# A change to a kernel

A Trainium2 kernel in raw Bass. Each change is traced through the code before it is run; then its result is given, and at the end why.

## The inputs

From the reference program:

~~~python
D_MODEL = 1024
BATCH = 1
SEQ = 256
DEPTH = 2
DEC_BATCH = 8
DEC_SEQ = 4
PAST_LEN = 2048
PAGE_SIZE = 128
MIX_WIDTH = D_MODEL
CONV_WIDTH = MIX_WIDTH // 2
CONV_K = 3
DN_HEADS = 4
DN_HEAD_DIM = (MIX_WIDTH - CONV_WIDTH) // DN_HEADS
DN_WIDTH = DN_HEADS * DN_HEAD_DIM
DN_CONV_K = 4
DN_CHUNK = 64
D_FF = 2816
N_EXPERTS = 8
TOP_K = 2
D_EXPERT = D_FF // 2
N_DENSE = (DEPTH + 1) // 2
N_MOE = DEPTH // 2
DEEPNORM_ALPHA = (2.0 * DEPTH) ** 0.25
DEEPNORM_BETA = (8.0 * DEPTH) ** -0.25
LN_EPS = 1e-5
RMS_EPS = 1e-6
OFF_CB = 0
OFF_CC = OFF_CB + CONV_WIDTH
OFF_CH = OFF_CC + CONV_WIDTH
OFF_QKV = OFF_CH + CONV_WIDTH
OFF_Z = OFF_QKV + 3 * DN_WIDTH
OFF_BETA = OFF_Z + DN_WIDTH
OFF_A = OFF_BETA + DN_HEADS
P_TOTAL = OFF_A + DN_HEADS
kernel_name = 'hymba_conv_gdn_deepnorm_adaln_step'
F32 = jnp.float32
_drawn_inputs = setup_inputs
def setup_inputs(seed: int = 0) -> dict:
    key = jax.random.key(seed)
    ks = jax.random.split(key, 32)
    nrm = jax.random.normal
    d = D_MODEL
    dt = jnp.exp(jax.random.uniform(ks[10], (DEPTH, DN_HEADS), F32, np.log(1e-3), np.log(1e-1)))
    return {
        'x_prompt': nrm(ks[0], (BATCH, SEQ, d), F32),
        'x_sample': nrm(ks[1], (DEC_BATCH, DEC_SEQ, d), F32),
        'state_conv': nrm(ks[2], (DEPTH, DEC_BATCH, CONV_K - 1, CONV_WIDTH), F32),
        'state_dn_conv': nrm(ks[3], (DEPTH, DEC_BATCH, DN_CONV_K - 1, 3 * DN_WIDTH), F32),
        'state_dn': 0.1 * nrm(ks[4], (DEPTH, DEC_BATCH, DN_HEADS, DN_HEAD_DIM, DN_HEAD_DIM), F32),
        'c_prompt': nrm(ks[5], (BATCH, d), F32),
        'c_sample': nrm(ks[6], (DEC_BATCH, d), F32),
        'w_in': nrm(ks[7], (DEPTH, d, P_TOTAL), F32) * d ** -0.5,
        'conv_w': nrm(ks[8], (DEPTH, CONV_K, CONV_WIDTH), F32) * CONV_K ** -0.5,
        'dn_conv_w': nrm(ks[9], (DEPTH, DN_CONV_K, 3 * DN_WIDTH), F32) * DN_CONV_K ** -0.5,
        'a_log': jnp.log(jax.random.uniform(ks[11], (DEPTH, DN_HEADS), F32, 1.0, 16.0)),
        'dt_bias': dt + jnp.log(-jnp.expm1(-dt)),
        'dn_norm_w': 1.0 + 0.02 * nrm(ks[12], (DEPTH, DN_HEAD_DIM), F32),
        'w_out': nrm(ks[13], (DEPTH, MIX_WIDTH, d), F32) * MIX_WIDTH ** -0.5 * DEEPNORM_BETA,
        'w_ada': nrm(ks[14], (DEPTH, d, 6 * d), F32) * d ** -0.5 * 0.2,
        'b_ada': 0.02 * nrm(ks[15], (DEPTH, 6 * d), F32),
        'ln_g': 1.0 + 0.02 * nrm(ks[16], (DEPTH, 2, d), F32),
        'ln_b': 0.02 * nrm(ks[17], (DEPTH, 2, d), F32),
        'w_ff_gate': nrm(ks[18], (N_DENSE, d, D_FF), F32) * d ** -0.5,
        'w_ff_up': nrm(ks[19], (N_DENSE, d, D_FF), F32) * d ** -0.5,
        'w_ff_down': nrm(ks[20], (N_DENSE, D_FF, d), F32) * D_FF ** -0.5 * DEEPNORM_BETA,
        'w_router': nrm(ks[21], (N_MOE, d, N_EXPERTS), F32) * d ** -0.5,
        'b_router': 0.01 * nrm(ks[22], (N_MOE, N_EXPERTS), F32),
        'w_exp_gate': nrm(ks[23], (N_MOE, N_EXPERTS, d, D_EXPERT), F32) * d ** -0.5,
        'w_exp_up': nrm(ks[24], (N_MOE, N_EXPERTS, d, D_EXPERT), F32) * d ** -0.5,
        'w_exp_down': nrm(ks[25], (N_MOE, N_EXPERTS, D_EXPERT, d), F32) * D_EXPERT ** -0.5 * DEEPNORM_BETA,
    }
def setup_inputs(seed=0):
    import zlib
    import numpy as np
    out = dict(_drawn_inputs(seed))
    spreads = {}
    factors = {'dn_norm_w': 7.359, 'b_router': 4.078}
    for name, (base, spread) in spreads.items():
        noise = np.random.default_rng([zlib.crc32(name.encode()), seed]).standard_normal(out[name].shape)
        drawn = base * np.exp(spread * noise) if base else spread * noise
        out[name] = jnp.asarray(drawn.astype(out[name].dtype))
    for name, factor in factors.items():
        out[name] = (out[name] * factor).astype(out[name].dtype)
    return out
~~~

## The kernel

This version passes the check below. Parts that the changes do not touch are left out, as marked.

~~~python
from contextlib import ExitStack
import concourse.bass as bass
from concourse import mybir
F32 = mybir.dt.float32
F32R = mybir.dt.float32r
ALU = mybir.AluOpType
ACT = mybir.ActivationFunctionType
AX_X = mybir.AxisListType.X
P = 128
D = 1024
KT = D // P
NP_ = 256
# ... lines 13 to 48 left out
GRP = {'A': (2, 3, [0, 1, 2, 3]), 'B': (6, 7, [4, 5, 6, 7])}
# ... lines 50 to 64 left out
for _r in range(DENSE, NE):
    SLOT_OFF[_r] = sum(w_ for _, _, w_ in SLOTS)
# ... lines 67 to 78 left out
NSLOT = sum(w_ for _, _, w_ in SLOTS)
# ... lines 80 to 119 left out
XG = x_blocks()
# ... lines 121 to 131 left out
def steps_of():
# ... lines 133 to 137 left out
    def more_ada(n=1):
        for _ in range(n):
# ... lines 140 to 151 left out
    for l in range(DEPTH):
# ... lines 153 to 160 left out
        fill = [(m, t) for m in range(6, 14) for t in range(2)]
        def filler(n=1):
            for _ in range(n):
# ... lines 164 to 168 left out
        def solve(k, lev):
            s.append((k, l, lev, 'A'))
# ... lines 171 to 434 left out
def diagonal(grp):
    return [(GRP[grp][y], slice(32 * g, 32 * g + 32)) for y, g in enumerate((0, 1) if grp == 'A' else (2, 3))]
# ... lines 437 to 445 left out
def program(nc, ins, outs, steps=None):
    steps = STEPS if steps is None else steps
    with ExitStack() as ctx:
# ... lines 449 to 451 left out
        def S(name):
            if name not in sems:
                sems[name] = ctx.enter_context(nc.semaphore(name))
            return sems[name]
        bank = [ctx.enter_context(nc.psum_tensor(f"bank{i}", [P, 512], F32)) for i in range(8)]
# ... lines 457 to 473 left out
        ident = sb("ident", [P, P])
        ones = sb("ones", [P, P])
# ... lines 476 to 499 left out
        base = nc.sbuf_base
        base = (base + 63) // 64 * 64
# ... lines 502 to 570 left out
        X = nc.alloc_sbuf_tensor_at("X", [P, NU, P], F32, offset=hi_at)
# ... lines 572 to 696 left out
        def _(sp):
# ... lines 698 to 818 left out
        def _(pool):
# ... lines 820 to 829 left out
            then(pool.memset(ones[:, :], 1.0))
            then(pool.memset(cT[:, :, :], 0.0))
            then(pool.memset(ident[:, :], 0.0))
            keep(ident[:, :], [[-1, P]], 0, 1, ALU.not_equal, 1.0)
# ... lines 834 to 891 left out
        def _(pe):
            def fill(base, b, nth=1):
                if base[b] + nth - 1 > 0:
                    pe.wait_ge(read[b], base[b] + nth - 1)
# ... lines 896 to 907 left out
            def x_tiles(b, t, g, xh, xl, start=True, stop=True):
                _, _, kk, w_ = XG[g]
# ... lines 910 to 915 left out
            def slot_tiles(out, g, xh, xl, start, stop):
                _, _, kk, w_ = XG[g]
                wh = hi_x[g % XSPLIT][:, 0:kk * w_].rearrange("p (k n) -> p k n", k=kk)
                wl = lo_x[g % XRAW][:, 0:kk * w_].rearrange("p (k n) -> p k n", k=kk)
                for k in range(kk):
                    pe.matmul(out, xh[:, k, :], wh[:, k, :], start=start and k == 0, stop=False)
                    pe.matmul(out, xh[:, k, :], wl[:, k, :], start=False, stop=False)
                    mm = pe.matmul(out, xl[:, k, :], wh[:, k, :], start=False, stop=stop and k == kk - 1)
                return mm
            def rest_block(g):
                r, b, kk, w_ = XG[g]
                rs = r - DENSE
                i = TILES[r][1]
                n_ = SLOTS[i][2]
                pe.wait_ge(S(f"x_full{g % XRAW}"), 16 * (g // XRAW + 1))
                if g == REST[0]:
                    pe.wait_ge(S("gb_made"), DENSE)
                    pe.wait_ge(S("x_up_read"), DENSE * XCB)
                if b < SUP:
                    ci, up, half = b // 4, b // 2 % 2, b % 2
                    x_, to = UG[:, 4 * half:4 * half + 4, SLOTS[i][1]:SLOTS[i][1] + n_], 2 * up + 1
                    first, last = half == 0, half == 1
                    if first and up:
                        pe.wait_ge(S("rest_hf_made"), 3 * rs + ci)
                    elif first:
                        pe.wait_ge(S("rest_sg_made"), 3 * rs + ci)
                        if ci == 0:
                            pe.wait_ge(S("slot_hl_made"), 3 * rs)
                            pe.wait_ge(S("rest_hx_made"), 3 * rs)
                else:
                    h, q = DOWN[b - SUP]
                    x_, to = HRX[:, 4 * q:4 * q + kk, P:P + n_], (5 if h else 7)
                    first, last = q == 0, q == 2
                    pe.wait_ge(S("rest_hx_made"), 3 * rs + q + 1)
                    if first and h == 0:
                        pe.wait_ge(S("y_scaled"), DENSE * XDB)
                        pe.wait_ge(S("sc_read"), 4 * rs)
                    elif first:
                        pe.wait_ge(S("slot_hl_made"), 3 * rs + 2)
                w = x_raw(g).rearrange("p (k n) -> p k n", k=kk)
                for k in range(kk):
                    for q, (c0, c1) in enumerate(columns(i, w_)):
                        mm = pe.matmul(bank[to][n_ * q:n_ * q + n_, 0:c1 - c0], x_[:, k, :], w[:, k, c0:c1],
                                       start=first and k == 0, stop=last and k == kk - 1)
                mm.then_inc(S("rest_mm"), 1)
            def rest_due(g):
                if g + REST_AHEAD in REST:
                    rest_block(g + REST_AHEAD)
            def mean_part(d):
                return pe.matmul(bank[6][:, 0:N], ones[:, :], xT[:, d, :], start=(d == 0), stop=(d == KT - 1))
            def turn_past(l, base):
                pe.wait_ge(S("past_loaded"), 32 * (l + 1))
                fill(base, 6)
                for j in range(QT):
                    pe.transpose(bank[6][:, 24 * j:24 * j + 24], SIN[0:24, j * P:j * P + P], ident[0:24, 0:24])
                for j in range(CT):
# ... lines 972 to 977 stand in the diff
                    mm = pe.matmul(bank[7][32 * (d % 4):32 * (d % 4) + 32, 0:N], wba[:, l, d, :], UM[:, d, :],
                                   start=(d < 4), stop=(d >= 4))
                return mm
            def sum_rows(src):
                for h in range(H):
                    mm = pe.matmul(bank[2][32 * h:32 * h + 32, 0:N], ones[:, 0:32], src[:, h, :], start=True, stop=True)
                return mm
            def step(s, i, base):
                n, m, a = POS[i]
                k = s[0]
                l = s[1] if len(s) > 1 else 0
                if k == 'start':
                    pe.wait_ge(S("ident_made"), 1)
                    pe.wait_ge(S("x_loaded"), 48)
                    for d in range(KT):
                        for c in range(3):
                            rows = min(P, N - c * P)
                            mm = pe.transpose(bank[d][:, c * P:c * P + rows], XIN[0:rows, c, d * P:d * P + P],
                                              ident[0:rows, 0:rows])
                        mm.then_inc(full[d], 1)
                elif k == 'params':
                    pe.wait_ge(S("p_loaded"), 160)
                    fill(base, 0)
                    for c in range(3):
                        mm = pe.transpose(bank[0][:, c * P:c * P + P], PIN[:, c, :], ident[:, :])
                    mm.then_inc(full[0], 1)
                    fill(base, 1)
                    pe.matmul(bank[1][:, 0:16], ones[0:1, :], ROW[0:1, :], start=True, stop=True).then_inc(full[1], 1)
                    fill(base, 2)
                    pe.wait_ge(S("c_silu"), 1)
                    for d in range(KT):
                        mm = pe.transpose(bank[2][:, d * 9:d * 9 + 9], CSI[:, d * P:d * P + P], ident[0:9, 0:9])
                    mm.then_inc(full[2], 1)
                elif k == 'ada':
                    if a == 0:
                        pe.wait_ge(read[2], base[2])
                    c = s[2]
                    two = paired(l, c)
                    if c % (2 if two else 4) == 0:
                        fill(base, 4)
                    for half in range(2):
                        slot = (n + half) % RAW
                        pe.wait_ge(S(f"raw_full{slot}"), 16 * ((n + half) // RAW + 1))
                        if not two:
                            d = 2 * (c % 4) + half
                            for g in range(4):
                                mm = pe.matmul(bank[4][32 * g:32 * g + 32, :], cT[:, d, :], raw[:, slot, g * 512:g * 512 + 512],
                                               start=(d == 0), stop=(d == KT - 1))
                            mm.then_inc(S("ada_used"), 1)
                        elif half == 1:
                            for d in (0, 2):
                                for x in range(2):
                                    for y in range(2):
                                        at, w_ = 32 * (2 * x + y), raw[:, (n + x) % RAW, (d + y) * 512:(d + y) * 512 + 512]
                                        mm = pe.matmul(bank[4][at:at + 32, :], cT[:, c % 2 * 4 + d + y, :], w_,
# ... lines 1033 to 1042 left out
                elif k == 'adaT':
# ... lines 1044 to 1047 left out
                    for j in range(4):
                        if paired(l, s[2]):
                            mm = pe.matmul(bank[5][:, 18 * j:18 * j + 18], adas[:, j * P:j * P + P], sel2[:, :, :], start=True, stop=True)
                        else:
                            mm = pe.transpose(bank[5][:, j * P:j * P + P], adas[:, j * P:j * P + P], ident[:, :])
# ... lines 1053 to 1081 left out
                    j = THREE.index(s[1:])
                    fill(base, t)
                    pe.wait_ge(S("tile_split"), j + 1)
                    wh = home[HOMES[j]]
                    wl = lo_x[W_SLOT['pt', *s[1:3]]][:, :].rearrange("p (k n) -> p k n", k=KT)
                    for d in range(KT):
                        if s[2:] == FIRST3 and d % 4 == 0:
                            pe.wait_ge(S("u_low_made"), 2 * l + d // 4 + 1)
                        mm = mm3(bank[t][:, 0:N], wh[:, d, :], wl[:, d, t * P:t * P + P], UH2[d // 4][:, d % 4, :], UL[:, d, :],
                                 d == 0, d == KT - 1)
                    mm.then_inc(full[t], 1)
                elif k in ('pt', 'pa'):
                    t = s[3]
                    slot = W_SLOT['pt', *s[1:3]]
                    if t == 0:
                        pe.wait_ge(S(f"raw_full{slot}"), 16 * (W_TURN[s[:3]] + 1))
                    late = ('pa', *s[1:]) in STEPS
                    if k == 'pa' or not late:
                        fill(base, t)
                    w_ = raw[:, slot, :].rearrange("p (k n) -> p k n", k=KT)
                    for d in range(KT // 2 if k == 'pt' and late else 0, KT // 2 if k == 'pa' else KT):
                        mm = pe.matmul(bank[t][:, 0:N], w_[:, d, t * P:t * P + P], UM[:, d, :], start=(d == 0), stop=(d == KT - 1))
                    if k == 'pt':
                        mm.then_inc(full[t], 1)
                elif k == 'wo':
                    t = s[3]
                    x = W_SPLIT[s[:3]]
                    if t == 0:
                        pe.wait_ge(S("lo_made"), x + 1)
                    if (s[2], t) != (0, 1):
                        fill(base, t)
                    if s[2] > 0:
                        tiles(None, t, t, x, KT, WIH, WIL).then_inc(full[t], 1)
                    elif t == 0:
                        wh = hi[half_of(x)][:, :].rearrange("p (k n) -> p k n", k=KT)
                        wl = lo[half_of(x)][:, :].rearrange("p (k n) -> p k n", k=KT)
                        for ds in [W_LOW[0:6]] + [(d,) for d in W_LOW[6:]]:
                            for y in range(2):
                                if y == 1 and ds[0] == W_LOW[0]:
                                    fill(base, 1)
                                for d in ds:
                                    if y == 0:
                                        pe.wait_ge(S("w_split"), KT * l + W_LOW.index(d) + 1)
                                    mm = mm3(bank[y][:, 0:N], wh[:, d, y * P:y * P + P], wl[:, d, y * P:y * P + P],
                                             WIH[:, d, :], WIL[:, d, :], d == W_LOW[0], d == W_LOW[-1])
                                if ds[-1] == W_LOW[-1]:
                                    mm.then_inc(full[y], 1)
                    if s[2] == 3:
                        if t == 0:
                            fill(base, 6)
                        for d in (range(4), range(4, 6))[t]:
                            mean_part(d)
                elif k == 'ss':
                    pe.wait_ge(S("squared"), 2 * H * l + H * (1 if s[2] == 'k' else 2))
# ... lines 1136 to 1141 stand in the diff
                        fill(base, b)
                        pe.matmul(bank[b][:, 0:N], ones[32 * h:32 * h + 1, :], src[32 * h:32 * h + 1, 0, :], start=True,
                                  stop=True).then_inc(full[b], 1)
                elif k == 'gc':
                    pe.wait_ge(S("g_made"), l + 1)
                    fill(base, 2)
                    g = small[:, 64:64 + NU]
                    pe.matmul(bank[2][:, 0:8], tri[:, :], g[:, 0:8], start=True, stop=True)
                    pe.matmul(bank[2][:, 8:9], tri4[:, :], g[:, 8:9], start=True, stop=True)
                    pe.matmul(bank[2][:, 16:24], ones[:, :], g[:, 0:8], start=True, stop=True)
                    pe.matmul(bank[2][:, 24:25], blk4[:, :], g[:, 8:9], start=True, stop=True).then_inc(full[2], 1)
                    for b, u0, n_ in ((3, 0, 4), (6, 4, 4), (7, 8, 1)):
                        fill(base, b)
# ... lines 1155 to 1162 stand in the diff
                elif k == 'tokk' or k == 'tokv':
                    if k == 'tokk':
                        pe.wait_ge(S("k_normed"), l + 1)
                    else:
                        pe.wait_ge(S("v8_made"), l + 1)
                    t0 = H if k == 'tokk' else 2 * H
                    for q, b in enumerate((2, 3, 6) if k == 'tokk' else (7, 2, 3)):
                        fill(base, b)
                        for x, u in enumerate([4 * q + y for y in range(4)] if q < 2 else [8]):
                            src = KV8[:, 0 if k == 'tokk' else 1, :] if u == DEC else \
                                QKV[:, t0 + u // 2, (u % 2) * P:(u % 2) * P + P]
                            mm = pe.transpose(bank[b][:, x * P:x * P + P], src, ident[:, :])
# ... lines 1175 to 1180 stand in the diff
                    for q, b in enumerate((6, 7, 2) if k == 'att' else (3, 6, 7)):
                        fill(base, b)
                        for x, u in enumerate([4 * q + y for y in range(4)] if q < 2 else [8]):
                            t0 = 0 if k == 'att' else H
                            if u == DEC:
                                wk, xq = KV8[:, 0, :], QKV[:, t0:t0 + H, NP_:N]
                            else:
                                cols = slice((u % 2) * P, (u % 2) * P + P)
                                wk, xq = QKV[:, H + u // 2, cols], QKV[:, t0 + u // 2, cols]
                            mm = pe.matmul(bank[b][:, x * P:x * P + P], wk, xq, start=True, stop=True)
                        mm.then_inc(full[b], 1)
                elif k == 'mt':
                    pe.wait_ge(S("m_made"), l + 1)
                    for q, b in enumerate((2, 3, 6)):
                        fill(base, b)
                        for x, u in enumerate([4 * q + y for y in range(4)] if q < 2 else [8]):
                            mm = pe.transpose(bank[b][:, x * P:x * P + P], M[:, u, :], ident[:, :])
                        mm.then_inc(full[b], 1)
                elif k == 'X' and s[3] == 'C':
                    fill(base, 5)
                    pe.matmul(bank[5][:, 0:P], MT[:, DEC, :], Tm[:, DEC, :], start=True, stop=True).then_inc(full[5], 1)
                elif k == 'Y' and s[3] == 'C':
                    fill(base, 5)
                    pe.matmul(bank[5][:, 0:P], X[:, DEC, :], TTm[:, DEC, :], start=True, stop=True).then_inc(full[5], 1)
# ... lines 1205 to 1210 stand in the diff
                        fill(base, GRP[s[3]][1])
                        for u in range(DEC):
                            for b, v in diagonal(s[3]):
                                mm = pe.matmul(bank[b][v, 32 * u:32 * u + 32], MT[v, u, v], Tm[v, u, v], start=True, stop=True)
                                if u == DEC - 1:
                                    mm.then_inc(full[b], 1)
                    else:
                        if s[2] == 32:
                            for b in (2, 3, 6, 7):
                                fill(base, b)
                        for x, u in enumerate(us):
                            for to, up, down in corners(s[2]):
                                mm = pe.matmul(bank[GRP[s[3]][to]][down, x * s[2]:x * s[2] + s[2]], MT[up, u, down], Tm[up, u, up],
                                               start=True, stop=True)
                                if x == len(us) - 1:
                                    mm.then_inc(full[GRP[s[3]][to]], 1)
                elif k == 'Y' and s[2] >= 32:
                    us = GRP[s[3]][2]
                    for to in ((0, 1) if s[2] == 32 else (0,)):
                        pe.wait_ge(read[GRP[s[3]][to]], base[GRP[s[3]][to]])
                    for to in ((0, 1) if s[2] == 32 else (1,)):
                        fill(base, GRP[s[3]][to])
                    for x, u in enumerate(us):
                        v = slice(x * s[2], x * s[2] + s[2])
                        for to, up, down in corners(s[2]):
                            b = GRP[s[3]][to if s[2] == 32 else 1]
                            if s[2] == 32:
                                pe.matmul(bank[b][down, v], TTm[down, u, down], X[down, u, up], start=True, stop=True)
                            mm = pe.matmul(bank[b][up, v], X[down, u, up], TTm[down, u, down], start=True, stop=True)
# ... lines 1240 to 1245 stand in the diff
                        for b, v in diagonal(s[3]):
                            pe.matmul(bank[b][v, 32 * u:32 * u + 32], TTm[v, u, v], X[v, u, v], start=True, stop=True)
                            mm = pe.matmul(bank[b][v, 32 * (DEC + u):32 * (DEC + u) + 32], X[v, u, v], TTm[v, u, v], start=True, stop=True)
                            if u == DEC - 1:
                                mm.then_inc(full[b], 1)
                elif k == 'wt':
                    for b in (3, 7):
                        pe.wait_ge(read[b], base[b])
                    fill(base, 2)
                    for h in range(H):
                        mm = pe.matmul(bank[2][:, h * P:h * P + P], R[:, h, :], TTm[:, 2 * h + 1, :], start=True, stop=True)
                    mm.then_inc(full[2], 1)
                    fill(base, 3)
                    pe.matmul(bank[3][:, 0:P], R[:, 4, :], TTm[:, DEC, :], start=True, stop=True).then_inc(full[3], 1)
                    fill(base, 6)
                    for h in range(H):
                        mm = pe.matmul(bank[6][:, h * P:h * P + P], TTm[:, 2 * h, :], VB[:, 2 * h, :], start=True, stop=True)
                    mm.then_inc(full[6], 1)
                elif k == 'c0':
                    pe.wait_ge(read[6], base[6])
                    pe.wait_ge(S("mem_loaded"), 16 * (l + 1))
                    pe.wait_ge(S("qd_made"), l + 1)
                    fill(base, 7)
                    for h in range(H):
                        mm = pe.matmul(bank[7][:, h * P:h * P + P], V[:, 2 * h, :], ATT[:, 2 * h, :], start=True, stop=True)
                    mm.then_inc(full[7], 1)
                    fill(base, 2)
                    for h in range(H):
                        mm = pe.matmul(bank[2][:, h * P:h * P + P], KD[:, 2 * h, :], V[:, 2 * h, :], start=True, stop=True)
                    mm.then_inc(full[2], 1)
                    fill(base, 3)
                    pe.wait_ge(read[3], base[3])
                    for x, m_ in enumerate((WM, QM)):
                        for q in range(NSEQ):
                            for h in range(H):
                                w_ = m_[:, h, :, :].rearrange("p q r -> p (q r)")[:, 32 * q:32 * q + 32]
                                mm = pe.matmul(bank[3][32 * h:32 * h + 32, x * P:x * P + P], w_, SD[:, q, h, :],
                                               start=(x == 0 and q == 0), stop=(x == 1 and q == NSEQ - 1))
                    mm.then_inc(full[3], 1)
                elif k == 'c1':
                    pe.wait_ge(read[2], base[2])
                    fill(base, 6)
                    for h in range(H):
                        pe.matmul(bank[6][:, h * P:h * P + P], TTm[:, 2 * h + 1, :], VB[:, 2 * h + 1, :], start=True, stop=False)
                        mm = pe.matmul(bank[6][:, h * P:h * P + P], WT[:, h, :], SP[:, h, :], start=False, stop=True)
                    mm.then_inc(full[6], 1)
                    fill(base, 3)
                    pe.matmul(bank[3][:, 0:P], TTm[:, DEC, :], VB[:, DEC, :], start=True, stop=True).then_inc(full[3], 1)
                elif k == 'c2':
                    pe.wait_ge(read[6], base[6])
                    pe.wait_ge(read[3], base[3])
                    fill(base, 7)
                    for h in range(H):
                        pe.matmul(bank[7][:, h * P:h * P + P], SP[:, h, :], QD[:, h, :], start=True, stop=False)
                        mm = pe.matmul(bank[7][:, h * P:h * P + P], V[:, 2 * h + 1, :], ATT[:, 2 * h + 1, :], start=False, stop=True)
# ... lines 1301 to 1307 left out
                    pe.matmul(bank[3][:, 0:P], WQ[:, 1, :], ident[:, :], start=False, stop=True).then_inc(full[3], 1)
# ... lines 1309 to 1313 left out
                    for h, b in enumerate((2, 3, 6, 7)):
                        pe.matmul(bank[b][:, :], KD[32 * h:32 * h + 32, DEC, :],
                                  VX[32 * h:32 * h + 32, 4 * q:4 * q + 4, :], start=True, stop=True).then_inc(full[b], 1)
                elif k == 'on':
                    pe.wait_ge(S("o_squared"), l + 1)
                    fill(base, 2)
                    sum_rows(SQO).then_inc(full[2], 1)
                elif k == 'cs_out':
                    pe.wait_ge(S("cs_taken"), l + 1)
                    fill(base, 6)
                    for j in range(CT):
                        mm = pe.transpose(bank[6][0:18, j * P:j * P + P], CSC[:, j, :], ident[:, :])
                    mm.then_inc(full[6], 1)
                elif k == 'lnm':
                    which = 2 * l + s[2]
                    if s[2] == 0:
                        pe.wait_ge(S("x_added"), which + 1)
                        parts = (6, 7)
                    elif l % 2 == 0:
                        pe.wait_ge(S("down_read0"), 3)
                        mean_part(4)
                        mean_part(5)
                        pe.wait_ge(S("x_added"), which + 1)
                        parts = (6, 7)
                    else:
                        for pair in range(4):
                            pe.wait_ge(S("sc_read"), 4 * (NE - DENSE - 1) + pair + 1)
                            if pair < 3:
                                mean_part(2 * pair)
                                mean_part(2 * pair + 1)
                        parts = (6, 7)
                    for d in parts:
                        mm = mean_part(d)
                    mm.then_inc(full[6], 1)
                elif k == 'lnv':
                    which = 2 * l + s[2]
                    fill(base, 7)
                    for d in range(KT):
                        if d % 2 == 0:
                            pe.wait_ge(S("x_squared"), QTR * which + d // 2 + 1)
                        mm = pe.matmul(bank[7][:, 0:N], ones[:, :], XSQ[:, d, :], start=(d == 0), stop=(d == KT - 1))
                    mm.then_inc(full[7], 1)
                elif k == 'ffn':
                    for b in (0, 1, 2, 3, *DOWN_BANKS[1]):
                        fill(base, b)
                    def up_block(r, b, first):
                        name, v = lo_of(m + b)
                        pe.wait_ge(S(name), r * 6 + v)
                        pair = b % 2
                        c = b // 2
                        if not (first and c == 0):
                            pe.wait_ge(S("ffn_gate_read") if pair == 0 else S("ffn_up_read"), r * 3 + c)
                        if r == 0 and b == 0 and first:
                            s_ = half_of(m)
# ... lines 1368 to 1373 stand in the diff
                                        mm = mm3(bank[t][:, 0:N], wh[:, k, t * P:t * P + P], wl[:, k, t * P:t * P + P],
                                                 UH[:, k, :], UL[:, k, :], k == 0, k == KT - 1)
                        else:
                            for t in range(2):
                                mm = tiles(None, 2 * pair + t, t, m + b, KT, UH, UL)
                        mm.then_inc(S("ffn_mm"), 1)
                    for b in range(6):
                        up_block(0, b, True)
                    for r in range(1, UP_ROUNDS):
                        for b in range(6):
                            up_block(r, b, False)
                    for b in range(6 * UP_ROUNDS, 2 * UP_CB):
                        up_block(0, b, False)
                    m2 = m + 2 * UP_CB
                    pe.wait_ge(S("ffn_gate_read"), UP_CB)
                    for r in range(0, 2):
                        for c in range(2):
                            for q in range(3):
                                b = 3 * c + q
                                name, v = lo_of(m2 + b)
                                pe.wait_ge(S(name), r * 6 + v)
                                pe.wait_ge(S("h_split"), 4 * q + DOWN_K[q] // 2)
                                if q == 0:
                                    pe.wait_ge(S(f"down_read{c}"), r + 1)
                                for t in range(2):
                                    mm = tiles(None, DOWN_BANKS[c][t], t, m2 + b, DOWN_K[q], HH[:, 8 * q:8 * q + DOWN_K[q], :],
                                               HL[:, 8 * q:8 * q + DOWN_K[q], :], start=(q == 0), stop=(q == 2))
                                mm.then_inc(S("ffn_mm"), 1)
                            if r == 1:
                                mean_part(2 * c)
                                mean_part(2 * c + 1)
                elif k == 'moe':
                    fill(base, 7)
                    pe.matmul(bank[7][0:TT, P:2 * P], ones[:, 0:TT], tri[:, :], start=True, stop=True)
                    pe.matmul(bank[7][0:TT, 2 * P:P + WMAX], ones[:, 0:TT], tri[:, 0:WMAX - P], start=True, stop=False)
                    pe.matmul(bank[7][0:TT, 2 * P:P + WMAX], ones[:, 0:TT], ones[:, 0:WMAX - P], start=False,
                              stop=True).then_inc(full[7], 1)
                    def turn_u(q, chunks=range(NTT)):
                        for c in chunks:
                            for d in (2 * q, 2 * q + 1):
                                mm = pe.transpose(bank[NTT * (q // 2) + c][0:TT, d % 4 * P:d % 4 * P + P],
                                                  U32[:, d, c * TT:c * TT + TT], ident[:, :])
# ... lines 1416 to 1424 stand in the diff
                                           start=(d < 4), stop=(d >= 4))
                        if q == QTR - 1:
                            mm.then_inc(S("logits_made"), 1)
                        if q == 0:
                            turn_u(0)
                        if q == 1:
                            pe.wait_ge(read[7], base[7] + 1)
                            for c in range(NTT):
                                pe.matmul(bank[7][0:TT, NE * c:NE * c + NE], ones[0:1, 0:TT], BR[0:1, :], start=(c == 0), stop=False)
                    turn_u(1, (0,))
                    pe.wait_ge(S("logits_copied"), 1)
                    for c in range(NTT):
                        mm = pe.matmul(bank[7][0:TT, NE * c:NE * c + NE], pb[:, c * TT:c * TT + TT], sel[:, 0:NE],
# ... lines 1438 to 1443 stand in the diff
                    for x in (2, 1, 0):
                        mm = pe.matmul(v, ones[0:TT, 0:TT], SELP[:, x:x + NTT + 1, :].rearrange("p c j -> p (c j)"),
                                       start=False, stop=(x == 0))
                    mm.then_inc(S("placed"), 1)
                    for b in (3, 4, 5):
                        fill(base, b)
                    turn_u(2)
                    turn_u(3)
# ... lines 1452 to 1457 stand in the diff
                        if v == 3:
                            pe.wait_ge(S("onehot_made"), NE - DENSE)
                        if 3 <= v < 6:
                            pe.wait_ge(S("uth_made"), v + 1)
                            pe.wait_ge(S("utl_made"), v + 1)
                        if v >= 6:
                            before = UG_ORDER[v - 6]
                            pe.wait_ge(S("ug_read_dve" if before % 2 else "ug_read_act"), before // 2 + 1)
                        for x, ut in enumerate((UTH, UTL)):
                            if v == 0 and x == 1:
                                pe.wait_ge(S("utl_made"), 3)
                            for c in range(NTT):
                                mm = pe.matmul(bank[v % 6][:, 0:c1 - c0], ut[:, c, d * P:d * P + P], OH[:, c, c0:c1],
                                               start=(x == 0 and c == 0), stop=(x == 1 and c == NTT - 1))
                        mm.then_inc(S("ug_full"), 1)
                    pe.wait_ge(S("u_split"), QTR * (l + 1))
                    pe.wait_ge(S("ug_read_act"), KT - 1)
                    pe.wait_ge(S("ug_read_dve"), KT - 1)
                    def slot_masks(i):
                        r, off, w_ = SLOTS[i]
                        if i >= 2:
                            pe.wait_ge(S("st_read"), i - 1)
                        for c in range(NTT):
                            for q in range(SPREAD[i]):
                                if SPREAD[i] == 1:
                                    pe.transpose(bank[6 + i % 2][0:w_, c * TT:c * TT + TT],
                                                 OH[:, c, off:off + w_].bitcast(F32), ident[0:TT, 0:TT])
                                else:
                                    pe.matmul(bank[6 + i % 2][w_ * q:w_ * q + w_, c * TT:c * TT + TT],
                                              OH[:, c, off:off + w_].bitcast(F32), ident[0:TT, 0:TT], start=True, stop=True)
                        for c in range(NTT):
                            for q in range(SPREAD[i]):
                                mm = pe.matmul(bank[6 + i % 2][w_ * q:w_ * q + w_, N:N + 1], OH[:, c, off:off + w_].bitcast(F32),
                                               GATR[:, c, r:r + 1], start=(c == 0), stop=(c == NTT - 1))
                        if i == len(SLOTS) - 1:
                            for c in range(NTT):
                                mm = pe.matmul(bank[6 + i % 2][0:1 + NSEQ, N + 8:N + 8 + w_], seqs[0:TT, c // 2, :],
                                               OH[:, c, off:off + w_].bitcast(F32), start=(c == 0), stop=(c == NTT - 1))
                        mm.then_inc(S("st_full"), 1)
                    for g in range(XFIRST[DENSE]):
                        r, b, kk, w_ = XG[g]
                        j = b // 2
                        if b == XUP - 2:
                            pe.wait_ge(S("x_gate_read"), r * XCB + j)
                            pe.wait_ge(S("dg_made"), 1)
                            for c in range(NTT):
                                mm = pe.matmul(bank[1][:, c * TT:c * TT + TT], ones[0:TT, :],
                                               DG[:, r, c, :], start=True, stop=True)
                            mm.then_inc(S("gb_summed"), 1)
                        rest_due(g)
                        pe.wait_ge(S("x_lo_made"), g + 1)
                        if g == 1:
                            pe.wait_ge(S("ug_read_act"), KT)
                            pe.wait_ge(S("ug_read_dve"), KT)
                        if b < XUP:
# ... lines 1513 to 1531 left out
                    def turn_h(r, ci):
# ... lines 1533 to 1545 left out
                        for f in range(CHUNK[ci]):
                            mm = pe.transpose(bank[b0 + f // 2][:, f % 2 * w_:f % 2 * w_ + w_],
                                              HFX[0:w_, 0, f * P:f * P + P], ident[0:w_, 0:w_])
                        mm.then_inc(S("ht_full"), 1)
                    def turn_rest(r, ci):
# ... lines 1551 to 1560 left out
                        for j, fs in enumerate(rest_tiles(i, ci)):
                            w_ = SLOTS[i][2] * len(fs)
                            mm = pe.transpose(bank[(0 if ci == 2 else 4) + j][:, 2 * P:2 * P + w_],
                                              HFX[0:w_, 1, j * P:j * P + P], ident[0:w_, 0:w_])
# ... lines 1565 to 1583 left out
                    def gate_rows(j):
                        pe.wait_ge(read[3], base[3] + j)
                        if j < 2:
                            for x in range(4):
                                mm = pe.transpose(bank[3][0:1 + NSEQ, x * P:x * P + P], mod[:, l, 5 * KT + 4 * j + x, :],
                                                  ident[:, :])
# ... lines 1590 to 1594 left out
                    def turn_x(c, h):
# ... lines 1596 to 1604 left out
                        for j in range(4):
                            pe.matmul(bank[Y_BANKS[c, h]][0:Y_ROWS[c], j * P:j * P + P],
                                      xT[:, 4 * h + j, c * P:c * P + Y_ROWS[c]], ident[:, :], start=(j == 0), stop=False)
# ... lines 1608 to 1665 left out
        def _(act):
# ... lines 1667 to 1698 left out
            def step(s, i, base):
# ... lines 1700 to 1929 left out
                elif k == 'moe':
                    act.wait_ge(S("logits_made"), 1)
                    act.copy(pb[:, 0:N], bank[6][:, 0:N]).then_inc(S("logits_copied"), 1)
                    def ut_hi(x):
                        act.wait_ge(S("ut_full"), x + 1)
                        v = slice(x // NTT * 512, x // NTT * 512 + 512)
                        act.copy(UTH[:, x % NTT, v], bank[x][0:TT, :]).then_inc(S("uth_made"), 1)
# ... lines 1937 to 2059 left out
        def _(dve):
# ... lines 2061 to 2108 left out
            def step(s, i, base):
# ... lines 2110 to 2345 left out
                elif k == 'tm':
                    then(dve.tensor_tensor(Tm[:, :, :], M[:, :, :], rep(lev[1][:, :], 1, NU), ALU.mult))
                    then(dve.tensor_tensor(Tm[:, :, :], rep(ident[:, :], 1, NU), Tm[:, :, :], ALU.subtract))
                    dve.wait_ge(read[6], base[6])
                    then(dve.tensor_tensor(TTm[:, :, :], MT[:, :, :], rep(lev1T[:, :], 1, NU), ALU.mult))
                    dve.tensor_tensor(TTm[:, :, :], rep(ident[:, :], 1, NU), TTm[:, :, :], ALU.subtract).then_inc(S("t_made"), 1)
# ... lines 2352 to 2359 left out
                elif k == 'X' and s[2] < 32:
# ... lines 2361 to 2364 left out
                    for b, _ in diagonal(s[3]):
                        dve.wait_ge(read[b], base[b] + 1)
                elif k == 'Y' and s[2] < 32:
# ... lines 2368 to 2372 left out
                    for b, _ in diagonal(s[3]):
                        dve.wait_ge(read[b], base[b] + 1)
                elif k == 'X':
                    b, _, us = GRP[s[3]]
                    n_ = len(us)
                    if s[2] >= 32:
# ... lines 2379 to 2383 left out
                        for to, _, _ in corners(s[2]):
                            dve.wait_ge(read[GRP[s[3]][to]], base[GRP[s[3]][to]] + 1)
                        return
                elif k == 'Y':
                    b, bt, us = GRP[s[3]]
                    n_ = len(us)
                    if s[2] >= 32:
# ... lines 2391 to 2399 left out
                        for to, _, _ in corners(s[2]):
# ... lines 2401 to 2544 left out
                elif k == 'moe':
# ... lines 2546 to 2564 left out
                    def ut_lo(x):
                        dve.wait_ge(S("uth_made"), x + 1)
                        v = slice(x // NTT * 512, x // NTT * 512 + 512)
                        dve.tensor_tensor(UTL[:, x % NTT, v], bank[x][0:TT, :], UTH[:, x % NTT, v].bitcast(F32),
                                          ALU.subtract).then_inc(S("utl_made"), 1)
# ... lines 2570 to 2599 left out
                    def gates():
# ... lines 2601 to 2607 left out
                        for c in range(NTT):
                            op = dve.tensor_tensor(DG[:, :, c, :], rep(ident[0:TT, 0:TT], 1, DENSE),
# ... lines 2610 to 2767 left out
~~~

## The check

Each version is built for the chip and then run in the instruction-level simulator with its race detector on. The run must end, and the outputs must be finite and agree with the reference within bounds. A version can fail by a data race, a semaphore race, a deadlock, NaN or inf, wrong values, a read of memory that it has not written, or a refusal by the build. The simulator fills memory that was never written with NaN and refuses most reads of bytes that still belong to an earlier tile. The race detector takes semaphore waits and drains, with what follows from them, as order. Queue order serves between TensorE's matmuls and transposes, except in the row-tile case below; on another engine it does not order a compute instruction's write after an earlier compute instruction's read, whatever the distance. It also counts as data races, when nothing orders them, two engines on one PSUM bank and 32-partition quadrant, reads included; two matmuls from different row tiles of one tiling mode into one bank and quadrant; and two Pool instructions in which different Q7 cores both read or both write the same 16 partitions, the cores being counted from each operand's start partition. A wait on an engine's compute instruction covers its earlier compute instructions. Most reads of SBUF or PSUM bytes last written under another tensor's name are refused, padding included.

## Change 1, to the kernel above

~~~diff
--- before.py
+++ after.py
@@ -972,6 +972,9 @@
                     o_ = 24 * QT + 16 * j
                     mm = pe.transpose(bank[6][:, o_:o_ + 16], SIN[0:16, (QT + j) * P:(QT + j) * P + P], ident[0:16, 0:16])
                 mm.then_inc(full[6], 1)
+            def spin(b, c, n):
+                for _ in range(n):
+                    pe.matmul(bank[b][:, c:c + P], ones[:, :], ident[:, :], start=True, stop=True)
             def ba_pair(l, q):
                 pe.wait_ge(S("u_made"), QTR * 2 * l + q + 1)
                 for d in (2 * q, 2 * q + 1):
@@ -1136,6 +1139,9 @@
                     fill(base, 2)
                     sum_rows(SQ if s[2] == 'k' else SQQ).then_inc(full[2], 1)
                 elif k == 'sp':
+                    if s[2] == 'o' and l > 0:
+                        fill(base, 2)
+                        spin(2, 0, 5)
                     pe.wait_ge(S("o_norm" if s[2] == 'o' else "norm_made"), l + 1 if s[2] == 'o' else 2 * l + 1 + (s[2] == 'q'))
                     src = RBO if s[2] == 'o' else RB
                     for h, b in enumerate((2, 3, 6, 7)):
@@ -1155,8 +1161,10 @@
                         pe.matmul(bank[b][:, 0:n_ * P], ones[:, :], GU[:, u0:u0 + n_, :], start=True, stop=True).then_inc(full[b], 1)
                 elif k == 'st_out':
                     q = s[2]
+                    fill(base, 5)
+                    if q == 0:
+                        spin(5, 0, 4)
                     pe.wait_ge(S("past_taken"), l + 1)
-                    fill(base, 5)
                     for j in range(4):
                         mm = pe.transpose(bank[5][0:27, j * P:j * P + P], CST[:, 4 * q + j, :], ident[:, :])
                     mm.then_inc(full[5], 1)
@@ -1175,6 +1183,8 @@
                         mm.then_inc(full[b], 1)
                 elif k == 'att' or k == 'kk':
                     if k == 'att':
+                        fill(base, 6)
+                        spin(6, 0, 4)
                         pe.wait_ge(S("q_normed"), l + 1)
                     else:
                         pe.wait_ge(S("k_normed"), l + 1)
@@ -1205,6 +1215,9 @@
                 elif k == 'X':
                     b, _, us = GRP[s[3]]
                     if s[2] == 2:
+                        if s[3] == 'A':
+                            fill(base, 5)
+                            spin(5, 0, 4)
                         pe.wait_ge(S("t_made"), l + 1)
                     fill(base, b)
                     if s[2] < 32:
@@ -1240,6 +1253,9 @@
                             if x == len(us) - 1:
                                 mm.then_inc(full[b], 1)
                 elif k == 'Y':
+                    if s[3] == 'A' and s[2] > 2:
+                        fill(base, 5)
+                        spin(5, 0, 3)
                     for b, _ in diagonal(s[3]):
                         fill(base, b)
                     for u in range(DEC):
@@ -1368,6 +1384,7 @@
                             wh = hi[s_][:, :].rearrange("p (k n) -> p k n", k=KT)
                             wl = lo[s_][:, :].rearrange("p (k n) -> p k n", k=KT)
                             for q in range(QTR):
+                                spin(3, 0, 17 if q == 0 else 3)
                                 pe.wait_ge(S("u_split"), QTR * l + q + 1)
                                 for t in range(2):
                                     for k in (2 * q, 2 * q + 1):
@@ -1416,9 +1433,10 @@
                             if q % 2 == 1:
                                 mm.then_inc(S("ut_full"), 1)
                     pe.wait_ge(S("router_loaded"), 32)
-                    for b in (6, 0, 1, 2):
+                    for b in (6, 0, 1, 2, 5):
                         fill(base, b)
                     for q in range(QTR):
+                        spin(5, 0, 11 if q == 0 else 3)
                         pe.wait_ge(S("u_made"), QTR * (2 * l + 1) + q + 1)
                         for d in (2 * q, 2 * q + 1):
                             mm = pe.matmul(bank[6][32 * (d % 4):32 * (d % 4) + 32, 0:N], WR[:, d, :], U32[:, d, :],
@@ -1438,6 +1456,7 @@
                                        start=False, stop=(c == NTT - 1))
                     mm.then_inc(S("logits_turned"), 1)
                     turn_u(1, (1, 2))
+                    spin(5, 0, 10)
                     pe.wait_ge(S("sel_made"), 1)
                     v = bank[6][0:TT, 4 * NE:8 * NE]
                     pe.matmul(v, tri[0:TT, 0:TT], SELP[:, NTT:2 * NTT + 1, :].rearrange("p c j -> p (c j)"), start=True, stop=False)
@@ -1452,6 +1471,9 @@
                     for v, u in enumerate(UG_ORDER):
                         d, c0, c1 = u // 2, UG_CUT[u % 2], UG_CUT[u % 2 + 1]
                         if v == 0:
+                            pe.wait_ge(S("uth_made"), 1)
+                            pe.wait_ge(S("utl_made"), 1)
+                            spin(0, 0, 4)
                             pe.wait_ge(S("uth_made"), 3)
                             pe.wait_ge(S("utl_made"), 1)
                             pe.wait_ge(S("onehot_made"), 2)
~~~

### Trace

1. The diff, in order.
 - New helper `spin(b, c, n)`: n fp32 matmuls of `ones` and `ident` into `bank[b][:, c:c+128]`, `start=True, stop=True`, with no increment.
 - `sp`, `s[2] == 'o'`, l > 0: `fill(base, 2)` and 5 spins in bank 2 ahead of the `o_norm` wait.
 - `st_out`: `fill(base, 5)` moved above `past_taken`, 4 spins in bank 5 at q == 0.
 - `att`: `fill(base, 6)` and 4 spins in bank 6.
 - `X` level 2, group A: `fill(base, 5)`, 4 spins in bank 5.
 - `Y` group A, level above 2 in the small-level branch: the same with 3 spins.
 - `ffn`, first block: spins in bank 3, 17 and then 3 for each of the remaining q.
 - `moe`: bank 5 joins the fill list; spins in bank 5 (11, then 3 each, then 10); 4 spins in bank 0 before v == 0, after `uth_made` >= 1 and `utl_made` >= 1.

2. Operands of `spin`. `ones` and `ident` are both [128, 128] in SBUF. The output is 128 fp32 columns, 512 bytes, at column 0, so it stays in one 2 KiB bank, and TensorE writes PSUM. Pool writes `ones` by `then(pool.memset(ones...))`, before `ident`, and `start` waits `ident_made` >= 1 at the head of the PE stream. A wait on that Pool chain covers its earlier instructions, so both are written before any spin. Both are still read by passing code in late steps (`mean_part`, `turn_u`), so their bytes stay theirs. The matmuls that read them write no SBUF, so no new write meets them.

3. Semaphore counts. `spin` increments nothing, so `full[b]` and `read[b]` keep their totals. `fill` waits `read[b] >= base[b] + nth - 1`; with nth 1 that is every counted read of earlier steps. No reader is released by a spin.

4. `sp`. `on` puts `sum_rows(SQO)` in bank 2 and increments `full[2]`. The norm that raises `o_norm` is computed from it. Could the earlier fill block PE before something that the reader needs? That read precedes `o_norm`, and the same PE step needed both waits already before writing bank 2, so swapping them blocks nothing new. After the spins, h = 0 writes `bank[2][:, 0:N]` with `ones[0:1, :]`, one contraction row at row tile 0.
 Is a 128-row spin followed by a 32-row-tile matmul in one bank a row-tile conflict? The check names different row tiles of one tiling mode. The spin spans the whole array and the follower is in the 32-row mode, so they are not two row tiles of one mode. The Trainium skill's tensor page says matmuls start and complete in program order, and queue order serves here. The follower has `start=True`, so it clears the bank's bits and overwrites columns 0 to 287; spin columns 0 to 127 lie inside that range. No spin value survives.

5. `st_out`. Two waits stood back to back with nothing between them: `past_taken`, then `fill(base, 5)`. Reversed, both still precede every transpose. The spins need only the fill, as they read neither CST nor anything that `past_taken` guards. For q = 0 the four transposes of [128, 27] then cover rows 0:27 of bank 5 in columns 0:512, so any row a reader takes is fresh. For q = 1 and later no spin runs. Both sides use 128 contraction rows. Closed.

6. `att`. The loop's first bank was already b = 6 with `fill(base, 6)`. The fill is only advanced past `q_normed`. The latest users of bank 6 before `att` are printed steps such as `X` and `Y` of group B; their reads are earlier steps in `base[6]`. The q part of `sp` is read to form the normed q, so its read comes before `q_normed` can. Is a partial sum open in bank 6? The long-lived one, `mean_part`, begins in `wo` with s[2] == 3 after its own `fill(base, 6)`, or in `ffn` at r == 1, and ends in `lnm`; `att` precedes the output projection of its layer, and the att loop would overwrite the bank anyway. Units 0 to 3 overwrite columns 0:512 with `start=True`.

7. `X` level 2 A and `Y` A levels above 2. These waits on bank 5 are new, not moved. Which steps use bank 5: `adaT`, `st_out`, `X`/`Y` of group C. Each ends in `full[5]` and the next one starts with a fill of bank 5. A C result still waiting to be read is protected, since `base[5]` counts it and the spin waits for its read. Could that read depend on a later PE instruction? It belongs to an earlier step; the reader's lines for C and `adaT` are left out, so no cycle can be shown from them. The printed X and Y code waits on reads with `base + 1` inside the same step, which has readers finishing a step before moving on. No printed line holds a bank 5 read past its step. Partial sums: `pa`/`pt` stay in banks t, ada in bank 4, so bank 5 carries no open group. The spin leaves data that the next user overwrites with `start=True`. The diagonal matmuls then go to banks 2, 3 or 6, 7, other banks than 5. Closed as far as printed.

8. `ffn`. `for b in (0, 1, 2, 3, ...)` fills bank 3 before `up_block`. The spin runs for r 0, b 0 only, where pair = 0 and outputs are banks t = 0, 1. In the q loop, q = 0 gives 17 spins, q = 3 gives 3. Bank 3 gets its first real write at b = 1 (`2 * pair + t` = 3) with default start, after all spins. Its reader needs `ffn_mm` for block 1. The accumulations of banks 0 and 1 across q are untouched, as `first_mm` clears only its own 2 KiB bank, per the Trainium skill's PSUM page.

9. `moe`, bank 5. With NTT = 3, `turn_u(0)` and `turn_u(1)` write banks 0 to 2, `turn_u(2)` and `turn_u(3)` write banks 3 to 5. The last spin in bank 5 (the 10) precedes `for b in (3, 4, 5): fill` and `turn_u(2)`. ACT reads bank 5 as x = 5 only after `ut_full` >= 6, which needs `turn_u(3)`. So no reader and no live data meets a spin. Logits accumulate in bank 6 and bias sums in bank 7, other banks.

10. `moe`, bank 0. ACT reads it in `ut_hi(0)`, raising `uth_made` to 1; DVE reads it in `ut_lo(0)`, raising `utl_made` to 1. PE waits for both before the 4 spins. ACT may then read bank 1 or 2, a different bank. The real v = 0 group follows with `start=True` and was already released by `utl_made` >= 1. The extra waits are lower than or equal to those below, so they cannot block more. Both groups use full-height tiles (96 rows need the 128-row mode). Closed.

11. Weighing. No spin lands on unread data or in an open group; each target is filled first and overwritten by `start=True`. The riskiest access is the new bank 5 spin inside the solve, closed by `fill(base, 5)`; the remaining doubts are unseen bank 5 reader timing and the mode change in bank 2. The forecast is a pass.

Verdict before the run: it passes the check (chance of passing: 88 in 100).

### Result

The version passed the check. It also gave the right result on a Trainium2 chip.

## Why change 1 passed

A near version failed with a data race:

~~~text
PsumBankConflict: PSUM bank conflict (core 0): DVE READ(bank7) and the earlier PE WRITE(bank7) both use PSUM bank 7, partitions 0-31, and nothing orders them: the earlier instruction is PE instruction #4660 and engine DVE is only synchronized with PE instructions through #4648.
Prior Instruction I-6628 :  PE Matmult out=[dt.float32@bank7_set+384:[[512, 128], [1, 128]]] in=[dt.float32@ident_set:[[128, 128], [1, 128]], dt.float32@ones_set:[[128, 128], [1, 128]]] start_tensor_calc=True stop_tensor_calc=True tile_size=(128, 128) tile_position=(0, 0) 
[cut]
~~~

From that version to this one:

~~~diff
--- before.py
+++ after.py
@@ -1457,5 +1457,5 @@
                     mm.then_inc(S("logits_turned"), 1)
                     turn_u(1, (1, 2))
-                    spin(7, 3 * P, 10)
+                    spin(5, 0, 10)
                     pe.wait_ge(S("sel_made"), 1)
                     v = bank[6][0:TT, 4 * NE:8 * NE]
@@ -1472,5 +1472,7 @@
                         d, c0, c1 = u // 2, UG_CUT[u % 2], UG_CUT[u % 2 + 1]
                         if v == 0:
-                            spin(7, 3 * P, 6)
+                            pe.wait_ge(S("uth_made"), 1)
+                            pe.wait_ge(S("utl_made"), 1)
+                            spin(0, 0, 4)
                             pe.wait_ge(S("uth_made"), 3)
                             pe.wait_ge(S("utl_made"), 1)
~~~

The delicate place is the stretch of `moe` after `logits_turned`. The turned logits stand in bank 7, and DVE reads bank 7 while PE goes on. The spin there now targets bank 5, filled in the list `(6, 0, 1, 2, 5)` and next written by `turn_u(2)`/`turn_u(3)`, so it has no reader then. The spin before the one-hot matmuls targets bank 0, whose transposed tile is read through `ut_hi(0)` and `ut_lo(0)`. The added waits on `uth_made` >= 1 and `utl_made` >= 1 cover both reads.

The near version issued `spin(7, 3 * P, 10)` and `spin(7, 3 * P, 6)`. Its message names an output at `bank7_set+384`, which is column 3 * 128, with both operands at tile size (128, 128): a spin. DVE reads bank 7 while ordered with PE only through #4648, and the spin is #4660. Likely this is one of the ten issued after `logits_turned`; the message does not say which of the two calls. Separate columns do not help: the check's rule, and the Trainium skill's PSUM page, count any two engines on one bank and quadrant, reads included. The version that passed also gave the right result on a chip.

The trace in hindsight. Steps 9 and 10 decide it: bank 5 has no reader between its fill and `turn_u(2)`, and bank 0 is spun only after ACT's and DVE's reads. Step 9 notes bank 7 holds the bias sums but not that DVE's read of it is why the spin sits in bank 5.

Step 7 is false as a list: "Which steps use bank 5: `adaT`, `st_out`, `X`/`Y` of group C". `start` transposes into `bank[d]` up to 7, `turn_u` writes banks 3 to 5, and `rest_block` uses `(5 if h else 7)`. The fill covers earlier steps' counted reads all the same.

Steps 2 and 7 rest partly on left-out lines (the `ident_made` increment, bank 5's readers); step 9 infers NTT = 3. The pass settles the doubts about those readers and the mode change in bank 2 for the simulator.

To carry over. When filler matmuls are added to keep TensorE busy, check that their whole PSUM bank and quadrants, not just their columns, have no pending reader on another engine, and name the wait that covers the last read.
